# A change to a kernel

A Trainium2 kernel in Tile. Each change is traced through the code before it is run; then its result is given, and at the end why.

## The inputs

From the reference program:

~~~python
D_MODEL = 1024
BATCH = 1
SEQ = 1024
DEPTH = 2
CHUNK = 64
EPS = 1e-6
M_HEADS = 4
M_V = D_MODEL // 8
M_QK = M_V // 2
M_CONV = 4
G_HEADS = 4
G_V = D_MODEL // 16
G_QK = G_V // 2
G_RANK = 16
G_NORMALIZER = 16.0
R_HEADS = 4
R_V = D_MODEL // 16
R_QK = R_V // 2
ROPE_BASE = 10000.0
MAX_OFFSET = 4096
D_FF = 4 * D_MODEL
M_QK_W = M_HEADS * M_QK
M_V_W = M_HEADS * M_V
G_QK_W = G_HEADS * G_QK
G_V_W = G_HEADS * G_V
R_QK_W = R_HEADS * R_QK
R_V_W = R_HEADS * R_V
MIX = M_V_W + G_V_W + R_V_W
IN_SIZES = (M_QK_W, M_QK_W, M_V_W, M_HEADS, M_HEADS, M_V_W,
            G_QK_W, G_QK_W, G_V_W, G_RANK, G_V_W,
            R_QK_W, R_QK_W, R_V_W, R_V_W)
IN_COLS = sum(IN_SIZES)
kernel_name = 'hybrid_mlstm_gla_retention_sandwich'
_drawn_inputs = setup_inputs
def setup_inputs(seed: int = 0) -> dict:
    key = jax.random.key(seed)
    ks = jax.random.split(key, 20)
    f32 = jnp.float32
    def nrm(k, shape, scale):
        return jax.random.normal(k, shape, f32) * scale
    def gain(k, width):
        return 1.0 + nrm(k, (DEPTH, width), 0.02)
    x = nrm(ks[0], (BATCH, SEQ, D_MODEL), 1.0)
    offsets = jax.random.randint(ks[1], (BATCH, 1), 0, MAX_OFFSET, dtype=jnp.int32)
    positions = (offsets + jnp.arange(SEQ, dtype=jnp.int32)[None, :]).astype(jnp.int32)
    return {
        'x': x,
        'positions': positions,
        'norm_pre_mix': gain(ks[2], D_MODEL),
        'norm_post_mix': gain(ks[3], D_MODEL),
        'norm_pre_ffn': gain(ks[4], D_MODEL),
        'norm_post_ffn': gain(ks[5], D_MODEL),
        'w_in': nrm(ks[6], (DEPTH, D_MODEL, IN_COLS), D_MODEL ** -0.5),
        'mlstm_conv_w': nrm(ks[7], (DEPTH, M_CONV, 2 * M_QK_W), M_CONV ** -0.5),
        'mlstm_i_bias': nrm(ks[8], (DEPTH, M_HEADS), 0.1),
        'mlstm_f_bias': jnp.linspace(3.0, 6.0, M_HEADS, dtype=f32)[None, :] + nrm(ks[9], (DEPTH, M_HEADS), 0.1),
        'mlstm_norm': gain(ks[10], M_V_W),
        'gla_w_up': nrm(ks[11], (DEPTH, G_RANK, G_QK_W), G_RANK ** -0.5),
        'gla_gate_bias': nrm(ks[12], (DEPTH, G_QK_W), 0.1),
        'gla_norm': gain(ks[13], G_V_W),
        'ret_norm': gain(ks[14], R_V_W),
        'w_out': nrm(ks[15], (DEPTH, MIX, D_MODEL), MIX ** -0.5),
        'w_ff1': nrm(ks[16], (DEPTH, D_MODEL, D_FF), D_MODEL ** -0.5),
        'w_ff2': nrm(ks[17], (DEPTH, D_FF, D_MODEL), D_FF ** -0.5),
    }
def setup_inputs(seed=0):
    import zlib
    import numpy as np
    out = dict(_drawn_inputs(seed))
    spreads = {}
    factors = {'norm_pre_ffn': 2.846,
     'norm_post_ffn': 2.947,
     'mlstm_i_bias': 64.0,
     'mlstm_norm': 19.214,
     'gla_norm': 25.9,
     'ret_norm': 26.569,
     'norm_post_mix': 2.947}
    for name, (base, spread) in spreads.items():
        noise = np.random.default_rng([zlib.crc32(name.encode()), seed]).standard_normal(out[name].shape)
        drawn = base * np.exp(spread * noise) if base else spread * noise
        out[name] = __import__('jax').numpy.asarray(drawn.astype(out[name].dtype))
    for name, factor in factors.items():
        out[name] = (out[name] * factor).astype(out[name].dtype)
    return out
~~~

## The kernel

This version passes the check below. Parts that the changes do not touch are left out, as marked.

~~~python
import math
from contextlib import ExitStack
import numpy as np
import concourse.bass as bass
import concourse.tile as tile
from concourse import mybir
from concourse._compat import with_exitstack
F32 = mybir.dt.float32
F32R = mybir.dt.float32r
I32 = mybir.dt.int32
U8 = mybir.dt.uint8
AF = mybir.ActivationFunctionType
ALU = mybir.AluOpType
PSUM = bass.MemoryType.PSUM
DRAM = bass.MemoryType.DRAM
P = 128
D = 1024
T = 1024
DEPTH = 2
KT = D // P
NH = 2
TH = T // NH
NC = TH // P
QT = 256
EPS = 1e-6
DFF = 4 * D
LEVELS = (64, 32, 16, 8, 4, 2, 1)
VW = 516
BIG = 1e30
WPRIO = 6000
XPRIO = 8000
XLATE = 5800
EPRIO = 9000
NPRIO = 2500
RPRIO = 1500
PROWS = 114
@with_exitstack
def hybrid_trunk(ctx, tc, a, out):
    nc = tc.nc
    V, S, G, PE = nc.vector, nc.scalar, nc.gpsimd, nc.tensor
    cp = ctx.enter_context(tc.tile_pool(name="cp", bufs=1))
    wp = ctx.enter_context(tc.tile_pool(name="wp", bufs=3))
    up = ctx.enter_context(tc.tile_pool(name="up", bufs=16))
    accp = ctx.enter_context(tc.tile_pool(name="accp", bufs=8))
    tp = ctx.enter_context(tc.tile_pool(name="tp", bufs=4))
    np_ = ctx.enter_context(tc.tile_pool(name="np_", bufs=2))
    m1 = ctx.enter_context(tc.tile_pool(name="m1", bufs=1))
    m2 = ctx.enter_context(tc.tile_pool(name="m2", bufs=2))
    dr = ctx.enter_context(tc.tile_pool(name="dr", bufs=1, space=DRAM))
    pd = ctx.enter_context(tc.tile_pool(name="pd", bufs=2, space=PSUM))
    psc = ctx.enter_context(tc.tile_pool(name="psc", bufs=2, space=PSUM))
    pac = ctx.enter_context(tc.tile_pool(name="pac", bufs=3, space=PSUM))
    ptr = ctx.enter_context(tc.tile_pool(name="ptr", bufs=1, space=PSUM))
    dma = nc.sync.dma_start
    def after(later, earlier):
        tc.add_manual_dep(later.ins, earlier.ins.name,
                          mybir.DependencyInfo(mybir.DependencyClass.Sync, mybir.DependencyReason.DATA), reason="order")
    def behind(later, earlier):
        tc.add_manual_dep(later.ins, earlier.ins.name,
                          mybir.DependencyInfo(mybir.DependencyClass.NoSync, mybir.DependencyReason.DATA), reason="order")
    def const(name, shape, dt=F32):
        t = cp.tile(shape, dt, tag=name, name=name)
        dma(out=t, in_=a[name])
        return t
# ... lines 65 to 68 left out
    ones = cp.tile([P, P], F32, tag="ones", name="ones")
    G.memset(ones, 1.0)
    zeros = cp.tile([P, 1], F32, tag="zeros", name="zeros")
    G.memset(zeros, 0.0)
    epsc = cp.tile([P, 1], F32, tag="epsc", name="epsc")
    G.memset(epsc, EPS)
    onec = cp.tile([P, 1], F32, tag="onec", name="onec")
    G.memset(onec, 1.0)
    hD = [dr.tile([KT, P, TH], F32, tag=f"hD{h}", name=f"hD{h}") for h in range(NH)]
    pre_row = m1.tile([16, P], F32, tag="ge", name="pre_row", bufs=2)
    with tc.high_priority(offset=XPRIO):
        dma(out=pre_row, in_=a["norm_pre_mix"].rearrange("l (k p) -> (l k) p", p=P))
    prm = cp.tile([P, PROWS], F32, tag="prm", name="prm")
    pps = ptr.tile([P, 512], F32, tag="tr", name="pps0")
    PE.transpose(pps[:, 0:16], pre_row, ident[:16, :16])
    V.tensor_copy(out=prm[:, 0:16], in_=pps[:, 0:16])
    def load_params():
        prow = m1.tile([P, P], F32, tag="ge", name="prow", bufs=2)
        G.memset(prow, 0.0)
        for nm, r, n in (("norm_post_mix", 16, 16), ("norm_pre_ffn", 32, 16), ("norm_post_ffn", 48, 16),
                         ("mlstm_norm", 64, 8), ("gla_norm", 72, 4), ("ret_norm", 76, 4)):
            dma(out=prow[r:r + n, :], in_=a[nm].rearrange("l (k p) -> (l k) p", p=P))
        dma(out=prow[80:112, :], in_=a["mlstm_conv_w"].rearrange("l t (k p) -> (l t k) p", p=P))
        dma(out=prow[112:114, :], in_=a["gla_gate_bias"])
        pps = ptr.tile([P, 512], F32, tag="tr", name="pps1")
        PE.transpose(pps[:, 0:P], prow, ident)
        V.tensor_copy(out=prm[:, 16:PROWS], in_=pps[:, 16:PROWS])
    def pcol(l, key, i):
        if key == "mixn":
            c = 64 + 4 * l + i if i < 4 else 72 + 2 * l + i - 4 if i < 6 else 76 + 2 * l + i - 6
        elif key == "conv":
            c = 80 + 16 * l + i
        elif key == "gbias":
            c = 112 + l
        else:
            c = {"pre_mix": 0, "post_mix": 16, "pre_ffn": 32, "post_ffn": 48}[key] + 8 * l + i
        return prm[:, c:c + 1]
    ibs = cp.tile([4, DEPTH], F32, tag="ibs", name="ibs")
    fbs = cp.tile([4, DEPTH], F32, tag="fbs", name="fbs")
    ib = [ibs[:, l:l + 1] for l in range(DEPTH)]
    fb = [fbs[:, l:l + 1] for l in range(DEPTH)]
    def load_small():
        with nc.allow_non_contiguous_dma(reason="16 biases"):
            dma(out=ibs, in_=a["mlstm_i_bias"].rearrange("l h -> h l"))
            dma(out=fbs, in_=a["mlstm_f_bias"].rearrange("l h -> h l"))
    cosD = dr.tile([P, T], F32, tag="cosD", name="cosD")
    sinD = dr.tile([P, T], F32, tag="sinD", name="sinD")
    def rotary(hold):
        TWO_PI = 2.0 * math.pi
# ... lines 118 to 121 left out
        MAGIC = 12582912.0
        PI_LO = float(np.nextafter(np.float32(math.pi), np.float32(0)))
        halfpi = cp.tile([P, 1], F32, tag="halfpi", name="halfpi")
        G.memset(halfpi, math.pi / 2)
        posi = a["positions"]
        for s0 in range(0, T, 512):
            pi = accp.tile([P, 512], I32, tag="acc", name=f"pi{s0}")
            dma(out=pi, in_=posi[0:1, s0:s0 + 512].to_broadcast([P, 512]))
            ang = accp.tile([P, 512], F32, tag="acc", name=f"ang{s0}")
# ... lines 131 to 133 left out
            kk = accp.tile([P, 512], F32, tag="acc", name=f"kk{s0}")
# ... lines 135 to 139 left out
            sn = accp.tile([P, 512], F32, tag="acc", name=f"sn{s0}")
# ... lines 141 to 144 left out
            cs = accp.tile([P, 512], F32, tag="acc", name=f"cs{s0}")
# ... lines 146 to 149 left out
    cb = cp.tile([P, 768], F32, tag="c_b", name="c_b")
    lmask, dm, gin = cb[:, 0:128], cb[:, 128:640], cb[:, 640:768]
    lvm = cp.tile([P, len(LEVELS) * 64], U8, tag="lvm", name="lvm")
    def load_masks():
        dma(out=cb, in_=a["c_b"])
        lvf = m1.tile([P, len(LEVELS) * 64], F32, tag="mqk", name="lvf")
        dma(out=lvf, in_=a["c_lvm"])
        V.tensor_copy(out=lvm, in_=lvf)
    def zeroed(name, shape):
        t = cp.tile(shape, F32, tag=name, name=name)
        G.memset(t, 0.0)
        return t
# ... lines 162 to 169 left out
    def tick():
        for g in list(side):
            g[2] += g[1]
            while g[2] >= 1 and g in side:
                g[2] -= 1
                if next(g[0], 0) == 0:
                    side.remove(g)
    def beside(gen, rate=1.0, due=0.0):
        g = [gen, rate, due]
        side.append(g)
        return g
    def flush(*gs):
        for g in gs:
            if g in side:
                side.remove(g)
                for _ in g[0]:
                    pass
    def wslot(src, n, name, prio=WPRIO, loads=None):
        with tc.high_priority(offset=prio):
            raw = wp.tile([P, 4, 272], F32, tag="raw", name=f"r_{name}")
            ld = dma(out=raw[:, :, :n], in_=src.rearrange("(k p) c -> p k c", p=P))
            if loads:
                behind(ld, loads[-1])
                loads.append(ld)
            hi = wp.tile([P, 4, 272], F32R, tag="whi", name=f"h_{name}")
            lo = wp.tile([P, 4, 272], F32R, tag="wlo", name=f"l_{name}")
            S.copy(out=hi[:, :, :n], in_=raw[:, :, :n])
            V.tensor_tensor(out=lo[:, :, :n], in0=raw[:, :, :n], in1=hi[:, :, :n].bitcast(F32), op=ALU.subtract)
        return hi, lo
    def mm3(ps, ah, al, bh, bl, start, stop):
        PE.matmul(ps, al, bh, start=start, stop=False)
        PE.matmul(ps, ah, bl, start=False, stop=False)
        PE.matmul(ps, ah, bh, start=False, stop=stop)
    def split(src, name):
        hi = up.tile([P, TH], F32R, tag="uh", name=f"uh_{name}")
        lo = up.tile([P, TH], F32R, tag="ul", name=f"ul_{name}")
        S.copy(out=hi, in_=src)
        V.tensor_tensor(out=lo, in0=src, in1=hi.bitcast(F32), op=ALU.subtract)
        return hi, lo
    def fm_group(w, u, evac, name):
        nk = w.shape[0] // 512
        sl = [wslot(w[512 * k:512 * (k + 1), :], 256, f"{name}_{k}") for k in range(nk)]
        ps = [pd.tile([P, 512], F32, tag="d", name=f"d_{name}_{m}") for m in range(2)]
        for k in range(nk):
            for m in range(2):
                for j in range(4):
                    uh, ul = u[4 * k + j]
                    mm3(ps[m], sl[k][0][:, j, m * P:(m + 1) * P], sl[k][1][:, j, m * P:(m + 1) * P],
                        uh, ul, k == 0 and j == 0, k == nk - 1 and j == 3)
                if k == nk - 1:
                    with tc.high_priority(offset=EPRIO):
                        rest = evac(m, ps[m])
                    if rest:
                        with tc.high_priority(offset=RPRIO):
                            rest()
                tick()
    def tm_group(w, u, evac, name, sl=None):
        n = w.shape[1]
        if sl is None:
            sl = [wslot(w[512 * k:512 * (k + 1), :], n, f"{name}_{k}") for k in range(2)]
        for c in range(NC):
            ps = pd.tile([P, 512], F32, tag="d", name=f"d_{name}_{c}")
            for kt in range(KT):
                uh, ul = u[kt]
                cs = slice(c * P, (c + 1) * P)
                wh, wl = sl[kt // 4]
                mm3(ps[:, :n], uh[:, cs], ul[:, cs], wh[:, kt % 4, :n], wl[:, kt % 4, :n], kt == 0, kt == KT - 1)
            with tc.high_priority(offset=EPRIO):
                evac(c, ps)
            tick()
    def sumsq_add(ss, sq, first, eng=V):
        if first:
            return sq
        eng.tensor_tensor(out=ss, in0=ss, in1=sq, op=ALU.add)
        return ss
    def newton(r, v, t):
        S.activation(out=t, in_=r, func=AF.Square)
        V.scalar_tensor_tensor(out=v, in0=v, scalar=-0.5, in1=t, op0=ALU.mult, op1=ALU.mult)
        V.scalar_tensor_tensor(out=r, in0=v, scalar=1.5, in1=r, op0=ALU.add, op1=ALU.mult)
    def rstd_of(ss, name):
        return rstd_end(rstd_begin(ss, name), ss, name)
    def rstd_begin(ss, name):
        ps = psc.tile([P, 512], F32, tag="sc", name=f"nps_{name}")
        PE.matmul(ps, ones, ss, start=True, stop=True)
        return ps
    def rstd_end(ps, ss, name):
        v = np_.tile([P, TH], F32, tag="nt", name=f"nv_{name}", bufs=3)
        r = ss
        S.activation(out=r, in_=ps, func=AF.Ln, scale=1.0 / D, bias=epsc)
        V.tensor_scalar(out=v, in0=ps, scalar1=1.0 / D, scalar2=EPS, op0=ALU.mult, op1=ALU.add)
        S.activation(out=r, in_=r, func=AF.Exp, scale=-0.5)
        newton(r, v, ps)
        return r
    def square_sum(tiles, name):
        ss = None
        for kt in range(KT):
            if kt == 0:
                ss = np_.tile([P, TH], F32, tag="ss", name=f"ss_{name}", bufs=3)
                S.activation(out=ss, in_=tiles[0], func=AF.Square)
            else:
                sq = np_.tile([P, TH], F32, tag="nt", name=f"sq_{name}_{kt}", bufs=3)
                S.activation(out=sq, in_=tiles[kt], func=AF.Square)
                (V if kt >= KT - 3 else G).tensor_tensor(out=ss, in0=ss, in1=sq, op=ALU.add)
        return ss
    def pre_norm(h, l, key, name):
        ss = square_sum(h, name)
        return pre_norm_end(h, rstd_of(ss, name), l, key, name)
    def pre_norm_end(h, r, l, key, name):
        u = []
        for kt in range(KT):
            w = np_.tile([P, TH], F32, tag="nt", name=f"w_{name}_{kt}", bufs=3)
            V.scalar_tensor_tensor(out=w, in0=h[kt], scalar=pcol(l, key, kt), in1=r, op0=ALU.mult, op1=ALU.mult)
            u.append(split(w, f"{name}_{kt}"))
        return u
    def post_norm(half, acc, ss, l, key, name, store):
        return post_norm_end(half, acc, rstd_of(ss, name), l, key, name, store)
    def post_norm_end(half, acc, r, l, key, name, store):
        for kt in range(KT):
            hl = tp.tile([P, TH], F32, tag="hl", name=f"hl_{name}_{kt}", bufs=2)
            dma(out=hl, in_=hD[half][kt])
            V.tensor_tensor(out=acc[kt], in0=acc[kt], in1=r, op=ALU.mult)
            V.scalar_tensor_tensor(out=acc[kt], in0=acc[kt], scalar=pcol(l, key, kt), in1=hl, op0=ALU.mult, op1=ALU.add)
            if store:
                dma(out=hD[half][kt], in_=acc[kt])
        return acc
    class Proj:
        def __init__(self, l, half):
            n = f"{l}{half}"
            self.l, self.half, self.n = l, half, n
            self.fm = dr.tile([8, P, TH], F32, tag=f"pf{n}", name=f"pf{n}")
            self.v = dr.tile([TH, D], F32, tag=f"pv{n}", name=f"pv{n}")
            self.gate = dr.tile([8, P, TH], F32, tag=f"pg{n}", name=f"pg{n}")
            self.y = dr.tile([8, P, TH], F32, tag=f"py{n}", name=f"py{n}")
            self.gi = dr.tile([2, 2, 4, QT], F32, tag=f"gi{n}", name=f"gi{n}")
            self.gst = m2.tile([P, NC, 80], F32, tag="gst", name=f"gst{n}")
            G.memset(self.gst, 0.0)
    def gate_evac(pj, t0, silu, rr=None):
        def f(m, ps):
            t = t0 + m
            nm = f"g{pj.n}_{t}"
            x = tp.tile([P, TH], F32, tag="tmp", name=f"gx_{nm}")
# ... lines 311 to 314 left out
            z = tp.tile([P, TH], F32, tag="tmp", name=f"gz_{nm}")
# ... lines 316 to 327 left out
    def in_groups(pj, u, rn=(None, None), sl=None):
        l = pj.l
        rr, rc = rn
        w = a["w_in"][l]
        def fm(c0, t0):
            def ev(m, ps):
                x = tp.tile([P, TH], F32, tag="tmp", name=f"px{pj.n}_{t0 + m}")
                if rr is None:
                    S.copy(out=x, in_=ps)
                else:
                    V.tensor_tensor(out=x, in0=ps, in1=rr, op=ALU.mult)
                dma(out=pj.fm[t0 + m], in_=x)
            return lambda: fm_group(w[:, c0:c0 + 256], u, ev, f"in{pj.n}_{c0}")
        def tm(c0, c1, v0, extra=(), sl=None):
            def ev(c, ps):
                x = tp.tile([P, 256], F32, tag="tmp", name=f"pv{pj.n}_{c0}_{c}")
                if rc is None:
                    S.copy(out=x, in_=ps[:, :256])
                else:
                    S.mul(out=x, in_=ps[:, :256], mul=rc(c))
                dma(out=pj.v[c * P:(c + 1) * P, v0:v0 + 256], in_=x)
                for d0, s0, n in extra:
                    if rc is None:
                        V.tensor_copy(out=pj.gst[:, c, d0:d0 + n], in_=ps[:, s0:s0 + n])
                    else:
                        S.mul(out=pj.gst[:, c, d0:d0 + n], in_=ps[:, s0:s0 + n], mul=rc(c))
            return lambda: tm_group(w[:, c0:c1], u, ev, f"in{pj.n}_{c0}", sl)
        def gate(c0, t0, silu):
            return lambda: fm_group(w[:, c0:c0 + 256], u, gate_evac(pj, t0, silu, rr), f"in{pj.n}_{c0}")
        main = [tm(768, 1032, 256, ((0, 256, 4), (32, 260, 4)), sl),
                tm(1800, 2072, 512, ((64, 256, 16),)),
                fm(0, 0), fm(256, 2),
                tm(512, 768, 0),
                fm(1544, 4), fm(2328, 6),
                tm(2584, 2840, 768)]
        gates = [gate(1032, 0, False), gate(1288, 2, False), gate(2072, 4, True), gate(2840, 6, True)]
        return main, gates
    mcar = [None]
    def neg_softplus(x, e, name):
        S.activation(out=e, in_=x, func=AF.Abs)
        S.activation(out=e, in_=e, func=AF.Exp, scale=-1.0)
        S.activation(out=e, in_=e, func=AF.Ln, bias=onec[:x.shape[0]])
        V.scalar_tensor_tensor(out=x, in0=x, scalar=0.0, in1=e, op0=ALU.min, op1=ALU.subtract)
    def mixer(pj, prev, q):
        l, half = pj.l, pj.half
# ... lines 373 to 380 left out
        ps = ptr.tile([P, 512], F32, tag="tr", name=f"rt{nm}")
        for c in range(2):
            PE.transpose(ps[:80, c * P:(c + 1) * P], pj.gst[:, c0 + c, :], ident)
        st = m1.tile([36, QT], F32, tag="st", name=f"st{nm}")
        G.memset(st, 0.0)
        it = st[0:4, :]
        V.tensor_scalar(out=it, in0=ps[0:4, :QT], scalar1=ib[l], scalar2=None, op0=ALU.add)
        lf = m1.tile([4, QT], F32, tag="lf", name=f"lf{nm}")
        V.tensor_scalar(out=lf, in0=ps[32:36, :QT], scalar1=fb[l], scalar2=None, op0=ALU.add)
        gw = m1.tile([16, QT + P], F32, tag="ga", name=f"ga{nm}")
        dma(out=gw[:, QT:], in_=a["gla_w_up"][l])
        V.tensor_copy(out=gw[:, :QT], in_=ps[64:80, :QT])
        b = m1.tile([4, QT], F32, tag="b", name=f"b{nm}")
# ... lines 394 to 397 left out
        m = m2.tile([4, QT + 1], F32, tag="m", name=f"m{nm}")
# ... lines 399 to 402 left out
        V.tensor_tensor_scan(out=m[:, 1:], data0=lf, data1=it, initial=m[:, 0:1], op0=ALU.add, op1=ALU.max)
        mcar[0] = m
        gi = m1.tile([4, 2, QT], F32, tag="gi", name=f"gi{nm}")
        V.tensor_tensor(out=gi[:, 0, :], in0=m[:, 1:], in1=b, op=ALU.subtract)
        gv = gi.rearrange("h g (c t) -> h g c t", c=2)
        V.tensor_tensor(out=gv[:, 1], in0=m[:, 0:QT].rearrange("h (c t) -> h c t", c=2)[:, :, 0:1].to_broadcast([4, 2, P]),
                        in1=gv[:, 0], op=ALU.subtract)
        S.activation(out=gi[:, 1, :], in_=gi[:, 1, :], func=AF.Exp)
        dma(out=pj.gi[q].rearrange("g h t -> h g t"), in_=gi)
        V.tensor_tensor(out=it, in0=it, in1=b, op=ALU.subtract)
        S.activation(out=st[32:36, :], in_=m[:, 1:], func=AF.Exp, scale=-1.0)
        yield
        yield
        ps = ptr.tile([P, 512], F32, tag="tr", name=f"st{nm}")
        for c in range(2):
            PE.transpose(ps[:, c * 36:(c + 1) * 36], st[:, c * P:(c + 1) * P], ident[:36, :36])
        gT = m1.tile([P, 2, 36], F32, tag="gT", name=f"gT{nm}")
        V.tensor_copy(out=gT, in_=ps[:, :72].rearrange("p (c k) -> p c k", c=2))
        yield
        cv = m1.tile([P, 4, QT + 4], F32, tag="cv", name=f"cv{nm}")
        src = pj.fm.rearrange("k p t -> p k t")
# ... lines 424 to 431 left out
        mqk = m1.tile([P, 4, QT], F32, tag="mqk", name=f"mqk{nm}")
# ... lines 433 to 441 left out
        S.activation(out=z, in_=mqk, func=AF.Abs)
        S.activation(out=z, in_=z, func=AF.Exp, scale=-1.0)
        S.activation(out=z, in_=z, func=AF.Ln, bias=onec)
        V.scalar_tensor_tensor(out=z, in0=mqk, scalar=0.0, in1=z, op0=ALU.min, op1=ALU.subtract)
        S.activation(out=z, in_=z, func=AF.Exp)
        V.tensor_tensor(out=mqk[:, 0:2, :], in0=mqk[:, 0:2, :], in1=z[:, 0:2, :], op=ALU.mult)
        V.scalar_tensor_tensor(out=mqk[:, 2:4, :], in0=mqk[:, 2:4, :], scalar=64 ** -0.5, in1=z[:, 2:4, :], op0=ALU.mult, op1=ALU.mult)
        yield
        gqk = m1.tile([P, 2, QT], F32, tag="gqk", name=f"gqk{nm}")
        dma(out=gqk, in_=src[:, 4:6, t0:t0 + QT])
        gq, gk = gqk[:, 0, :], gqk[:, 1, :]
        V.tensor_scalar(out=gq, in0=gq, scalar1=float(np.float32(32 ** -0.5)), scalar2=None, op0=ALU.mult)
        ps = psc.tile([P, 512], F32, tag="sc", name=f"la{nm}")
        PE.matmul(ps[:, :QT], gw[:, QT:], gw[:, :QT], start=True, stop=True)
        la = m1.tile([P, QT], F32, tag="qe", name=f"la{nm}")
        S.activation(out=la, in_=ps[:, :QT], func=AF.Identity, bias=pcol(l, "gbias", 0))
        ge = m1.tile([P, QT], F32, tag="ge", name=f"ge{nm}", bufs=2)
        neg_softplus(la, ge, nm)
        B = m1.tile([P, QT], F32, tag="B", name=f"B{nm}")
# ... lines 461 to 464 left out
        def level_operands(li, s):
# ... lines 466 to 468 left out
            e = m1.tile([P, QT], F32, tag="ge", name=f"e{nm}_{s}", bufs=2)
# ... lines 470 to 480 left out
        qk = m1.tile([P, QT], F32, tag="ge", name=f"qk{nm}", bufs=2)
        V.tensor_tensor(out=qk, in0=gq, in1=gk, op=ALU.mult)
        ready = level_operands(0, LEVELS[0])
        yield
        ps = psc.tile([P, 512], F32, tag="sc", name=f"dd{nm}")
        for c in range(2):
            PE.matmul(ps[:, 4 * c:4 * c + 4], qk[:, c * P:(c + 1) * P], hsel, start=True, stop=True)
        dd = m1.tile([P, 8], F32, tag="dd", name=f"dd{nm}")
        V.tensor_copy(out=dd, in_=ps[:, :8])
        Pg = m1.tile([P, 2, 4, P], F32, tag="Pg", name=f"Pg{nm}")
        Pg8 = Pg.rearrange("p c h t -> p (c h) t")
        G.tensor_tensor(out=Pg8, in0=ident.unsqueeze(1).to_broadcast([P, 8, P]), in1=dd.unsqueeze(2).to_broadcast([P, 8, P]), op=ALU.mult)
        yield
        for li, s in enumerate(LEVELS):
# ... lines 495 to 497 left out
            ps = psc.tile([P, 512], F32, tag="sc", name=f"gs{nm}_{s}")
# ... lines 499 to 507 left out
        E1 = m1.tile([P, QT], F32, tag="E1", name=f"E1{nm}")
        S.activation(out=E1, in_=B, func=AF.Exp, scale=1.0 / 16.0)
        kd = m1.tile([P, QT], F32, tag="kd", name=f"kd{nm}")
        Bc = B.rearrange("p (c t) -> p c t", c=2)
        V.tensor_tensor(out=kd.rearrange("p (c t) -> p c t", c=2), in0=Bc[:, :, P - 1:P].to_broadcast([P, 2, P]), in1=Bc, op=ALU.subtract)
        S.activation(out=kd, in_=kd, func=AF.Exp, scale=1.0 / 16.0)
        V.tensor_tensor(out=kd, in0=kd, in1=gk, op=ALU.mult)
        qe = m1.tile([P, QT], F32, tag="qe", name=f"qe{nm}")
        V.tensor_tensor(out=qe, in0=gq, in1=E1, op=ALU.mult)
        yield
        rqk = m1.tile([P, 2, QT], F32, tag="rqk", name=f"rqk{nm}")
        dma(out=rqk, in_=src[:, 6:8, t0:t0 + QT])
        ct = m1.tile([P, 2, QT], F32, tag="k2", name=f"ct{nm}", bufs=3)
        g0 = half * TH + t0
        dma(out=ct[:, 0, :], in_=cosD[:, g0:g0 + QT])
        dma(out=ct[:, 1, :], in_=sinD[:, g0:g0 + QT])
        rot = m1.tile([P, 2, QT], F32, tag="k2", name=f"rot{nm}", bufs=3)
        V.stream_shuffle(out=rot, in_=rqk, mask=[(i + 16) % 32 for i in range(32)])
        V.tensor_tensor(out=rqk, in0=rqk, in1=ct[:, 0:1, :].to_broadcast([P, 2, QT]), op=ALU.mult)
        V.tensor_tensor(out=rot, in0=rot, in1=ct[:, 1:2, :].to_broadcast([P, 2, QT]), op=ALU.mult)
        V.tensor_tensor(out=rqk, in0=rqk, in1=rot, op=ALU.add)
        yield
        for c in range(2):
# ... lines 531 to 533 left out
            vt = m2.tile([P, 1028], F32, tag="vt", name=f"vt{cn}")
# ... lines 535 to 538 left out
            Gb = m1.tile([P, 4, P], F32, tag="k2", name=f"Gb{cn}", bufs=3)
            dma(out=Gb, in_=pj.gi[q, 0][:, cs].unsqueeze(0).to_broadcast([P, 4, P]))
            isb = m1.tile([P, 2, P], F32, tag="isb", name=f"isb{cn}")
# ... lines 542 to 547 left out
            psm = psc.tile([P, 512], F32, tag="sc", name=f"ms{cn}")
            for r in range(2):
                PE.matmul(psm[:, r * 256:(r + 1) * 256], mqk[:, 2 + r, cs], Qm[:, 2 * r:2 * r + 2, :], start=True, stop=True)
            E = m1.tile([P, 4, P], F32, tag="E", name=f"E{cn}", bufs=3)
            wk = m2.tile([P, 4], F32, tag="wk", name=f"wk{cn}")
# ... lines 553 to 558 left out
            qi = m1.tile([P, 2, P], F32, tag="qi", name=f"qi{cn}")
# ... lines 560 to 562 left out
            for r in range(2):
                pn = pac.tile([P, 512], F32, tag="ac", name=f"mn{cn}_{r}")
# ... lines 565 to 570 left out
            ps = ptr.tile([P, 512], F32, tag="tr", name=f"mk{cn}")
            for r in range(2):
                PE.transpose(ps[:, r * P:(r + 1) * P], mqk[:, 2 + r, cs], ident)
            kw = m1.tile([P, 4, 64], F32, tag="kt_", name=f"kw{cn}")
# ... lines 575 to 579 left out
            for r in range(2):
                ps = (psc if r else ptr).tile([P, 512], F32, tag="sc" if r else "tr", name=f"mu{cn}_{r}")
# ... lines 582 to 587 left out
            psr = psc.tile([P, 512], F32, tag="sc", name=f"rs{cn}")
            PE.matmul(psr, rqk[:, 1, cs], Qr, start=True, stop=True)
            Pr = m1.tile([P, 4, P], F32, tag="E", name=f"Pr{cn}", bufs=3)
            V.tensor_tensor(out=Pr, in0=psr.rearrange("p (h t) -> p h t", h=4), in1=dm.rearrange("p (h t) -> p h t", h=4), op=ALU.mult)
            qg = m1.tile([P, P], F32, tag="qg", name=f"qg{cn}")
            V.tensor_tensor(out=qg, in0=rqk[:, 0, cs], in1=gin, op=ALU.mult)
            yield
            gr = pac.tile([P, 512], F32, tag="ac", name=f"gr{cn}")
# ... lines 596 to 602 left out
            ps = ptr.tile([P, 512], F32, tag="tr", name=f"gk{cn}")
            PE.transpose(ps[:, 0:P], kd[:, cs], ident)
            PE.transpose(ps[:, P:2 * P], rqk[:, 1, cs], ident)
            kt_ = m1.tile([P, 2, P], F32, tag="kt_", name=f"kt{cn}")
# ... lines 607 to 610 left out
            ps = ptr.tile([P, 512], F32, tag="tr", name=f"gu{cn}")
# ... lines 612 to 620 left out
            sst = m2.tile([P, 12], F32, tag="sst", name=f"sst{cn}")
            y = [m2.tile([P, 4, P], F32, tag="yt", name=f"y{cn}{g}") for g in range(2)]
            rd = m2.tile([P, 8], F32, tag="rd", name=f"rd{cn}")
# ... lines 624 to 637 left out
            sc = m2.tile([P, 12], F32, tag="scl", name=f"scl{cn}")
# ... lines 639 to 651 left out
            for g in range(2):
                gt = m1.tile([P, 4, P], F32, tag="k2", name=f"gt{cn}{g}", bufs=3)
                dma(out=gt, in_=pj.gate.rearrange("k p t -> p k t")[:, 4 * g:4 * g + 4, tok:tok + P])
                ps = ptr.tile([P, 512], F32, tag="tr", name=f"yp{cn}{g}")
# ... lines 656 to 660 left out
    def mixer_tiles(n):
        ts_ = []
        for tag in ("mqk", "cv", "Pg"):
            t = m1.tile([P, 2, TH], F32, tag=tag, name=f"o{n}_{tag}")
            ts_ += [t[:, 0, :], t[:, 1, :]]
        for tag in ("gqk", "rqk"):
            t = m1.tile([P, TH], F32, tag=tag, name=f"o{n}_{tag}")
            ts_.append(t)
        return ts_
    def load_y(pj):
        n = pj.n
        y = []
        for kt in range(KT):
            hi = up.tile([P, TH], F32R, tag="uh", name=f"uh_y{n}_{kt}")
            lo = up.tile([P, TH], F32R, tag="ul", name=f"ul_y{n}_{kt}")
            dma(out=lo.bitcast(F32), in_=pj.y[kt])
            S.copy(out=hi, in_=lo.bitcast(F32))
            V.tensor_tensor(out=lo, in0=lo.bitcast(F32), in1=hi.bitcast(F32), op=ALU.subtract)
            y.append((hi, lo))
        return y
    def out_proj(pj, y, tiles=None):
        l, n = pj.l, pj.n
        acc = []
        ss = np_.tile([P, TH], F32, tag="ss", name=f"sso{n}", bufs=3)
        for g in range(4):
            def ev(m, ps):
                kt = 2 * g + m
                t = tiles[kt] if tiles else accp.tile([P, TH], F32, tag="acc", name=f"o{n}_{kt}")
                S.copy(out=t, in_=ps)
                acc.append(t)
                return lambda: block_sq(ss, t, tp.tile([P, TH], F32, tag="tmp", name=f"bo{n}_{kt}"), kt)
            fm_group(a["w_out"][l][:, 256 * g:256 * (g + 1)], y, ev, f"out{n}_{g}")
        return acc, ss
    def block_sq(ss, src, sq, kt):
        if kt == 0:
            S.activation(out=ss, in_=src, func=AF.Square)
        else:
            S.activation(out=sq, in_=src, func=AF.Square)
            V.tensor_tensor(out=ss, in0=ss, in1=sq, op=ALU.add)
    def ffn_steps(l, half, u, late=False, done=None):
        n = f"{l}{half}"
        st = {"acc": [None] * KT, "ss": None}
        hid = {}
        NCH = DFF // 512
        def f1(c, g):
            def ev(m, ps):
                f = 2 * g + m
                nm = f"hid{n}_{c}_{f}"
                r = tp.tile([P, TH], F32, tag="tmp", name=f"r_{nm}")
                S.activation(out=r, in_=ps, func=AF.Relu)
                hi = up.tile([P, TH], F32R, tag="uh", name=f"h_{nm}")
                lo = up.tile([P, TH], F32R, tag="ul", name=f"l_{nm}")
                S.activation(out=hi, in_=r, func=AF.Square)
                G.tensor_tensor(out=r, in0=r, in1=r, op=ALU.mult)
                V.tensor_tensor(out=lo, in0=r, in1=hi.bitcast(F32), op=ALU.subtract)
                hid[(c, f)] = (hi, lo)
            col = 512 * c + 256 * g
            fm_group(a["w_ff1"][l][:, col:col + 256], u, ev, f"f1{n}_{c}_{g}")
        def scratch(kt):
            if not late:
                return np_.tile([P, TH], F32, tag="nt", name=f"bf{n}_{kt}", bufs=3)
            return tp.tile([P, TH], F32, tag="tmp", name=f"bf{n}_{kt}")
        def f2(c, g):
            def ev(m, ps):
                kt = 2 * g + m
                if c == 0:
                    t = accp.tile([P, TH], F32, tag="acc", name=f"f{n}_{kt}")
                    V.tensor_copy(out=t, in_=ps)
                    st["acc"][kt] = t
                else:
                    t = st["acc"][kt]
                    V.tensor_tensor(out=t, in0=t, in1=ps, op=ALU.add)
                if c == NCH - 1:
                    if kt == 0:
                        st["ss"] = np_.tile([P, TH], F32, tag="ss", name=f"ssf{n}", bufs=3)
                    def rest():
                        sq = scratch(kt)
                        if done and kt == KT - 1:
                            S.activation(out=sq, in_=t, func=AF.Square)
                            st["last"] = sq
                        else:
                            block_sq(st["ss"], t, sq, kt)
                        if done:
                            done(kt, t)
                    return rest
            fm_group(a["w_ff2"][l][512 * c:512 * (c + 1), 256 * g:256 * (g + 1)], [hid[(c, f)] for f in range(4)], ev, f"f2{n}_{c}_{g}")
        steps = [lambda: f1(0, 0), lambda: f1(0, 1)]
        for c in range(NCH):
            if c + 1 < NCH:
                steps.append(lambda c=c: f1(c + 1, 0))
            if c + 2 == NCH:
                steps.append(lambda c=c: f1(c + 1, 1))
            for g in range(4):
                steps.append(lambda c=c, g=g: f2(c, g))
            if c + 2 < NCH:
                steps.append(lambda c=c: f1(c + 1, 1))
        return steps, st
    def run(steps):
        for s in steps:
            s()
    def mix(pj, prev):
        for q in range(2):
            yield from mixer(pj, prev, q)
    x_last = []
    def x_in(h, sl=None):
        u = [(up.tile([P, TH], F32R, tag="uh", name=f"uh_x{h}_{kt}"), up.tile([P, TH], F32R, tag="ul", name=f"ul_x{h}_{kt}"))
             for kt in range(KT)]
        rr = np_.tile([P, TH], F32, tag="ss", name=f"xrr{h}", bufs=3)
        gst = pj[0, h].gst
        rc = lambda c: gst[:, c, 8:9]
        xs, loads = [], []
        for c in range(NC):
            pool, tag = ((m1, "cv"), (m1, "Pg"), (m1, "mqk"), (m2, "vt"))[c]
            xt = pool.tile([P, D], F32, tag=tag, name=f"xin{h}_{c}")
# ... lines 775 to 784 left out
        def chunk(c):
# ... lines 786 to 789 left out
            ps = [pool.tile([P, 512], F32, tag=tag, name=f"xps{n}_{g}") for g in range(2)]
# ... lines 791 to 799 left out
            st = m2.tile([P, 12], F32, tag="sst", name=f"xst{n}")
            for g in range(2):
                junk = np_.tile([P, 512], F32, tag="nt", name=f"xsq{n}_{g}", bufs=3)
# ... lines 803 to 809 left out
            for g in range(2):
                w = m1.tile([P, 4, P], F32, tag="k2", name=f"xrw{n}_{g}", bufs=3)
# ... lines 812 to 818 left out
        def rows():
            rb = ptr.tile([P, 512], F32, tag="tr", name=f"xrb{h}")
            for c in range(NC):
                mm = PE.matmul(rb[:, c * P:(c + 1) * P], rc(c).to_broadcast([P, P]), ident, start=True, stop=True)
                behind(mm, xps[-1])
            V.tensor_copy(out=rr, in_=rb)
        return u, (rr, rc), rows
    pj = {(0, half): Proj(0, half) for half in range(NH)}
    sl0 = []
    u0, rn0, rows0 = x_in(0, sl0)
    ffn = {}
    def mix_norms(l, half, acc, ss, res, gap):
        for _ in range(gap[0]):
            yield 1
        n = f"pm{l}{half}"
        ps = rstd_begin(ss, n)
        with tc.high_priority(offset=NPRIO):
            h = post_norm_end(half, acc, rstd_end(ps, ss, n), l, "post_mix", n, True)
            n = f"uf{l}{half}"
            ss = square_sum(h, n)
        for _ in range(gap[1]):
            yield 1
        ps = rstd_begin(ss, n)
        with tc.high_priority(offset=NPRIO):
            res["u"] = pre_norm_end(h, rstd_end(ps, ss, n), l, "pre_ffn", n)
        res["h"] = h
    def ffn_norms(l, half, st, res, gap):
        for _ in range(gap[0]):
            yield 1
        n = f"pf{l}{half}"
        ps = rstd_begin(st["ss"], n)
        with tc.high_priority(offset=NPRIO):
            h = post_norm_end(half, st["acc"], rstd_end(ps, st["ss"], n), l, "post_ffn", n, l + 1 < DEPTH)
            if l + 1 < DEPTH:
                n = f"u{l + 1}{half}"
                ss = square_sum(h, n)
        for _ in range(gap[1]):
            yield 1
        if l + 1 == DEPTH:
            yield from final(half, h)
            return
        ps = rstd_begin(ss, n)
        with tc.high_priority(offset=NPRIO):
            res["u"] = pre_norm_end(h, rstd_end(ps, ss, n), l + 1, "pre_mix", n)
    def final(half, h):
        for c in range(NC):
            ot = m1.tile([P, D], F32, tag="Pg" if c % 2 else "cv", name=f"ot{half}_{c}")
            for g in range(2):
                ps = psc.tile([P, 512], F32, tag="sc", name=f"ops{half}_{c}_{g}")
                for j in range(4):
                    PE.transpose(ps[:, j * P:(j + 1) * P], h[4 * g + j][:, c * P:(c + 1) * P], ident)
                if g:
                    V.tensor_copy(out=ot[:, 512:], in_=ps)
                else:
                    S.copy(out=ot[:, :512], in_=ps)
            r0 = half * TH + c * P
            dma(out=out[0, r0:r0 + P, :], in_=ot)
            yield 1
    def residual_tokens(h, ht):
        for c in range(NC):
            if c < 2:
                t = m2.tile([P, D], F32, tag="vt", name=f"ht{c}")
                ht[c][:] = [t[:, 0:512], t[:, 512:D]]
            else:
                ht[c][:] = [m1.tile([P, 512], F32, tag=("k2", "E")[c - 2], name=f"ht{c}_{g}", bufs=3) for g in range(2)]
            for g in range(2):
                ps = psc.tile([P, 512], F32, tag="sc", name=f"hps{c}_{g}")
                for j in range(4):
                    PE.transpose(ps[:, j * P:(j + 1) * P], h[4 * g + j][:, c * P:(c + 1) * P], ident)
                S.copy(out=ht[c][g], in_=ps)
                yield 1
    def last_norm(l, ht):
        bank = [[None] * NC, [None] * NC]
        src = [[None] * NC, [None] * NC]
        def done(kt, t):
            g, j = divmod(kt, 4)
            S.mul(out=t, in_=t, mul=pcol(l, "post_ffn", kt))
            for c in range(NC):
                if j == 0:
                    pool, tag = ((pac, "ac"), (pac, "ac"), (pac, "ac"), (ptr, "tr"))[c] if g == 0 else \
                        ((psc, "sc"), (psc, "sc"), (pac, "ac"), (pac, "ac"))[c]
                    bank[g][c] = pool.tile([P, 512], F32, tag=tag, name=f"fin{g}_{c}")
                PE.transpose(bank[g][c][:, j * P:(j + 1) * P], t[:, c * P:(c + 1) * P], ident)
                if j == 3:
                    if g == 0:
                        src[g][c] = tp.tile([P, 512], F32, tag="tmp", name=f"fins{c}")
                        S.copy(out=src[g][c], in_=bank[g][c])
                    else:
                        src[g][c] = bank[g][c]
        def finish(half, ss, last):
            ps = ptr.tile([P, 512], F32, tag="tr", name="fss")
            for c in range(NC):
                PE.matmul(ps[:, c:c + 1], ss[:, c * P:(c + 1) * P], ones[:, 0:1], start=c == 0, stop=False)
            for c in range(NC):
                PE.matmul(ps[:, c:c + 1], last[:, c * P:(c + 1) * P], ones[:, 0:1], start=False, stop=c == NC - 1)
            v = m2.tile([P, NC], F32, tag="sst", name="fv")
            r = m2.tile([P, NC], F32, tag="scl", name="fr")
            V.tensor_scalar(out=v, in0=ps[:, 0:NC], scalar1=1.0 / D, scalar2=EPS, op0=ALU.mult, op1=ALU.add)
            S.activation(out=r, in_=v, func=AF.Ln)
            S.activation(out=r, in_=r, func=AF.Exp, scale=-0.5)
            newton(r, v, ps[:, 8:8 + NC])
            for c in range(NC):
                r0 = half * TH + c * P
                for g in range(2):
                    o = ht[c][g]
                    V.scalar_tensor_tensor(out=o, in0=src[g][c], scalar=r[:, c:c + 1], in1=o, op0=ALU.mult, op1=ALU.add)
                    dma(out=out[0, r0:r0 + P, 512 * g:512 * (g + 1)], in_=o)
        return done, finish
    AFTER, NEXT = 2, 9
    PARTS = 81
    main, gates = in_groups(pj[0, 0], u0, rn0, sl0)
    load_small()
    run(main[:2])
    rows0()
    load_params()
# ... lines 934 to 936 left out
    with tc.high_priority(offset=500):
        rotary(x_last[-1])
    run(main[2:6])
    m = beside(mix(pj[0, 0], None), 1.25)
    run(main[6:])
    m[1] = 1.0
    run(gates)
    m[1] = 1.55
    main, gates = in_groups(pj[0, 1], u1, rn1)
    run(main)
    run(gates[:1])
    flush(m)
    y = load_y(pj[0, 0])
    m = beside(mix(pj[0, 1], pj[0, 0]), PARTS / 140)
    o = out_proj(pj[0, 0], y)
    r = {}
    g = beside(mix_norms(0, 0, *o, r, (AFTER, 6)))
    run(gates[1:])
    flush(g)
    steps, st = ffn_steps(0, 0, r["u"])
    run(steps)
    flush(m)
    y = load_y(pj[0, 1])
    g = beside(ffn_norms(0, 0, st, r, (AFTER, NEXT)))
    o = out_proj(pj[0, 1], y, mixer_tiles("01"))
    flush(g)
    pj[1, 0] = Proj(1, 0)
    main, gates = in_groups(pj[1, 0], r["u"])
    g = beside(mix_norms(0, 1, *o, r, (AFTER, NEXT)))
    run(main)
    flush(g)
    m = beside(mix(pj[1, 0], None), PARTS / 130)
    run(gates)
    steps, st = ffn_steps(0, 1, r["u"])
    run(steps)
    flush(m)
    y = load_y(pj[1, 0])
    g = beside(ffn_norms(0, 1, st, r, (AFTER, NEXT)))
    o = out_proj(pj[1, 0], y, mixer_tiles("10"))
    flush(g)
    pj[1, 1] = Proj(1, 1)
    main, gates = in_groups(pj[1, 1], r["u"])
    g = beside(mix_norms(1, 0, *o, r, (AFTER, NEXT)))
    run(main)
    flush(g)
    m = beside(mix(pj[1, 1], pj[1, 0]), PARTS / 112)
    run(gates)
    steps, st = ffn_steps(1, 0, r["u"], late=True)
    run(steps[:-8])
    flush(m)
    o = out_proj(pj[1, 1], load_y(pj[1, 1]), mixer_tiles("11"))
    g = beside(mix_norms(1, 1, *o, r, (AFTER, 8)))
    run(steps[-8:])
    flush(g)
    ht = [[None, None] for c in range(NC)]
    g = [beside(residual_tokens(r["h"], ht)), beside(ffn_norms(1, 0, st, r, (3, 4)), 0.5)]
    done, finish = last_norm(1, ht)
    steps, st = ffn_steps(1, 1, r["u"], done=done)
    run(steps)
    flush(*g)
    finish(1, st["ss"], st["last"])
def _constants():
    p = np.arange(P)
# ... lines 1000 to 1019 left out
_INS = ["x", "positions", "norm_pre_mix", "norm_post_mix", "norm_pre_ffn", "norm_post_ffn", "w_in",
        "mlstm_conv_w", "mlstm_i_bias", "mlstm_f_bias", "mlstm_norm", "gla_w_up", "gla_gate_bias",
        "gla_norm", "ret_norm", "w_out", "w_ff1", "w_ff2"]
def _build(arrays):
    import concourse.bacc as _bacc
    nc = _bacc.Bacc("TRN2", target_bir_lowering=False, num_devices=1, dynamic_dma_scratch_size=1024)
    aps = {}
    for name, arr in arrays.items():
        aps[name] = nc.dram_tensor(f"in_{name}_dram", arr.shape, mybir.dt.from_np(arr.dtype), kind="ExternalInput").ap()
    out = nc.dram_tensor("out_0_dram", (1, T, D), F32, kind="ExternalOutput").ap()
    with tile.TileContext(nc) as tc:
        hybrid_trunk(tc, aps, out)
    return nc
def kernel(**inputs):
    from concourse.bass_utils import run_bass_kernel_spmd as _run
    arrays = {n: np.ascontiguousarray(inputs[n]) for n in _INS}
    arrays.update(_constants())
    nc = _build(arrays)
    r = _run(nc, [{f"in_{n}_dram": v for n, v in arrays.items()}], core_ids=[0])
    return r.results[0]["out_0_dram"]
~~~

## The check

Each version is built for the chip and then run in the instruction-level simulator with its race detector on. The run must end, and the outputs must be finite and agree with the reference within bounds. A version can fail by a data race, a semaphore race, a deadlock, NaN or inf, wrong values, a read of memory that it has not written, or a refusal by the build. The simulator fills memory that was never written with NaN and refuses most reads of bytes that still belong to an earlier tile. Tile gives a tile its slot at its first write; tiles of one tag take their slots in the order in which the code first writes them, while other ready work may be reordered; a deadlock over slots is found when the kernel is built. The race detector takes semaphore waits and drains, with what follows from them, as order. Queue order serves between TensorE's matmuls and transposes, except in the row-tile case below; on another engine it does not order a compute instruction's write after an earlier compute instruction's read, whatever the distance. It also counts as data races, when nothing orders them, two engines on one PSUM bank and 32-partition quadrant, reads included; two matmuls from different row tiles of one tiling mode into one bank and quadrant; and two Pool instructions in which different Q7 cores both read or both write the same 16 partitions, the cores being counted from each operand's start partition. A wait on an engine's compute instruction covers its earlier compute instructions. Most reads of SBUF or PSUM bytes last written under another tensor's name are refused, padding included.

## Change 1, to the kernel above

~~~diff
--- before.py
+++ after.py
@@ -37,7 +37,19 @@
 @with_exitstack
 def hybrid_trunk(ctx, tc, a, out):
     nc = tc.nc
-    V, S, G, PE = nc.vector, nc.scalar, nc.gpsimd, nc.tensor
+    V, S, G = nc.vector, nc.scalar, nc.gpsimd
+    dense = [None]
+    anchor = [None]
+    class Tensor:
+        def placed(self, i):
+            if anchor[0] is not None:
+                behind(i, anchor[0])
+            return i
+        def matmul(self, *args, **kw):
+            return self.placed(nc.tensor.matmul(*args, **kw))
+        def transpose(self, *args, **kw):
+            return self.placed(nc.tensor.transpose(*args, **kw))
+    PE = Tensor()
     cp = ctx.enter_context(tc.tile_pool(name="cp", bufs=1))
     wp = ctx.enter_context(tc.tile_pool(name="wp", bufs=3))
     up = ctx.enter_context(tc.tile_pool(name="up", bufs=16))
@@ -172,8 +184,10 @@
             g[2] += g[1]
             while g[2] >= 1 and g in side:
                 g[2] -= 1
+                anchor[0] = dense[0]
                 if next(g[0], 0) == 0:
                     side.remove(g)
+                anchor[0] = None
     def beside(gen, rate=1.0, due=0.0):
         g = [gen, rate, due]
         side.append(g)
@@ -197,14 +211,14 @@
             V.tensor_tensor(out=lo[:, :, :n], in0=raw[:, :, :n], in1=hi[:, :, :n].bitcast(F32), op=ALU.subtract)
         return hi, lo
     def mm3(ps, ah, al, bh, bl, start, stop):
-        PE.matmul(ps, al, bh, start=start, stop=False)
-        PE.matmul(ps, ah, bl, start=False, stop=False)
-        PE.matmul(ps, ah, bh, start=False, stop=stop)
-    def split(src, name):
+        nc.tensor.matmul(ps, al, bh, start=start, stop=False)
+        nc.tensor.matmul(ps, ah, bl, start=False, stop=False)
+        dense[0] = nc.tensor.matmul(ps, ah, bh, start=False, stop=stop)
+    def split(src, name, eng=V):
         hi = up.tile([P, TH], F32R, tag="uh", name=f"uh_{name}")
         lo = up.tile([P, TH], F32R, tag="ul", name=f"ul_{name}")
         S.copy(out=hi, in_=src)
-        V.tensor_tensor(out=lo, in0=src, in1=hi.bitcast(F32), op=ALU.subtract)
+        eng.tensor_tensor(out=lo, in0=src, in1=hi.bitcast(F32), op=ALU.subtract)
         return hi, lo
     def fm_group(w, u, evac, name):
         nk = w.shape[0] // 512
@@ -279,7 +293,7 @@
         for kt in range(KT):
             w = np_.tile([P, TH], F32, tag="nt", name=f"w_{name}_{kt}", bufs=3)
             V.scalar_tensor_tensor(out=w, in0=h[kt], scalar=pcol(l, key, kt), in1=r, op0=ALU.mult, op1=ALU.mult)
-            u.append(split(w, f"{name}_{kt}"))
+            u.append(split(w, f"{name}_{kt}", G if kt in (1, 3, 5) else V))
         return u
     def post_norm(half, acc, ss, l, key, name, store):
         return post_norm_end(half, acc, rstd_of(ss, name), l, key, name, store)
@@ -348,7 +362,7 @@
                 dma(out=pj.v[c * P:(c + 1) * P, v0:v0 + 256], in_=x)
                 for d0, s0, n in extra:
                     if rc is None:
-                        V.tensor_copy(out=pj.gst[:, c, d0:d0 + n], in_=ps[:, s0:s0 + n])
+                        S.copy(out=pj.gst[:, c, d0:d0 + n], in_=ps[:, s0:s0 + n])
                     else:
                         S.mul(out=pj.gst[:, c, d0:d0 + n], in_=ps[:, s0:s0 + n], mul=rc(c))
             return lambda: tm_group(w[:, c0:c1], u, ev, f"in{pj.n}_{c0}", sl)
@@ -744,16 +758,11 @@
                             done(kt, t)
                     return rest
             fm_group(a["w_ff2"][l][512 * c:512 * (c + 1), 256 * g:256 * (g + 1)], [hid[(c, f)] for f in range(4)], ev, f"f2{n}_{c}_{g}")
-        steps = [lambda: f1(0, 0), lambda: f1(0, 1)]
+        steps = [lambda c=c, g=g: f1(c, g) for c in range(2) for g in range(2)]
         for c in range(NCH):
-            if c + 1 < NCH:
-                steps.append(lambda c=c: f1(c + 1, 0))
-            if c + 2 == NCH:
-                steps.append(lambda c=c: f1(c + 1, 1))
-            for g in range(4):
-                steps.append(lambda c=c, g=g: f2(c, g))
+            steps += [lambda c=c, g=g: f2(c, g) for g in range(4)]
             if c + 2 < NCH:
-                steps.append(lambda c=c: f1(c + 1, 1))
+                steps += [lambda c=c, g=g: f1(c + 2, g) for g in range(2)]
         return steps, st
     def run(steps):
         for s in steps:
@@ -861,19 +870,19 @@
         with tc.high_priority(offset=NPRIO):
             res["u"] = pre_norm_end(h, rstd_end(ps, ss, n), l + 1, "pre_mix", n)
     def final(half, h):
-        for c in range(NC):
-            ot = m1.tile([P, D], F32, tag="Pg" if c % 2 else "cv", name=f"ot{half}_{c}")
-            for g in range(2):
+        for g in range(2):
+            for c in range(NC):
+                ot = m1.tile([P, 512], F32, tag=("Pg", "cv", "mqk", "Pg")[c], name=f"ot{half}_{c}_{g}")
                 ps = psc.tile([P, 512], F32, tag="sc", name=f"ops{half}_{c}_{g}")
                 for j in range(4):
                     PE.transpose(ps[:, j * P:(j + 1) * P], h[4 * g + j][:, c * P:(c + 1) * P], ident)
-                if g:
-                    V.tensor_copy(out=ot[:, 512:], in_=ps)
+                if c % 2:
+                    V.tensor_copy(out=ot, in_=ps)
                 else:
-                    S.copy(out=ot[:, :512], in_=ps)
-            r0 = half * TH + c * P
-            dma(out=out[0, r0:r0 + P, :], in_=ot)
-            yield 1
+                    S.copy(out=ot, in_=ps)
+                r0 = half * TH + c * P
+                dma(out=out[0, r0:r0 + P, 512 * g:512 * (g + 1)], in_=ot)
+                yield 1
     def residual_tokens(h, ht):
         for c in range(NC):
             if c < 2:
@@ -924,7 +933,7 @@
                     V.scalar_tensor_tensor(out=o, in0=src[g][c], scalar=r[:, c:c + 1], in1=o, op0=ALU.mult, op1=ALU.add)
                     dma(out=out[0, r0:r0 + P, 512 * g:512 * (g + 1)], in_=o)
         return done, finish
-    AFTER, NEXT = 2, 9
+    AFTER, NEXT = 2, 10
     PARTS = 81
     main, gates = in_groups(pj[0, 0], u0, rn0, sl0)
     load_small()
@@ -947,12 +956,14 @@
     run(gates[:1])
     flush(m)
     y = load_y(pj[0, 0])
-    m = beside(mix(pj[0, 1], pj[0, 0]), PARTS / 140)
+    m = beside(mix(pj[0, 1], pj[0, 0]), 0.45)
     o = out_proj(pj[0, 0], y)
+    m[1] = 0.0
     r = {}
     g = beside(mix_norms(0, 0, *o, r, (AFTER, 6)))
     run(gates[1:])
     flush(g)
+    m[1] = (PARTS - 7) / 112
     steps, st = ffn_steps(0, 0, r["u"])
     run(steps)
     flush(m)
@@ -962,7 +973,7 @@
     flush(g)
     pj[1, 0] = Proj(1, 0)
     main, gates = in_groups(pj[1, 0], r["u"])
-    g = beside(mix_norms(0, 1, *o, r, (AFTER, NEXT)))
+    g = beside(mix_norms(0, 1, *o, r, (4, 12)))
     run(main)
     flush(g)
     m = beside(mix(pj[1, 0], None), PARTS / 130)
@@ -976,7 +987,7 @@
     flush(g)
     pj[1, 1] = Proj(1, 1)
     main, gates = in_groups(pj[1, 1], r["u"])
-    g = beside(mix_norms(1, 0, *o, r, (AFTER, NEXT)))
+    g = beside(mix_norms(1, 0, *o, r, (4, 12)))
     run(main)
     flush(g)
     m = beside(mix(pj[1, 1], pj[1, 0]), PARTS / 112)
@@ -984,12 +995,14 @@
     steps, st = ffn_steps(1, 0, r["u"], late=True)
     run(steps[:-8])
     flush(m)
-    o = out_proj(pj[1, 1], load_y(pj[1, 1]), mixer_tiles("11"))
-    g = beside(mix_norms(1, 1, *o, r, (AFTER, 8)))
-    run(steps[-8:])
+    y = load_y(pj[1, 1])
+    run(steps[-8:-7])
+    o = out_proj(pj[1, 1], y, mixer_tiles("11"))
+    g = beside(mix_norms(1, 1, *o, r, (1, 8)))
+    run(steps[-7:])
     flush(g)
     ht = [[None, None] for c in range(NC)]
-    g = [beside(residual_tokens(r["h"], ht)), beside(ffn_norms(1, 0, st, r, (3, 4)), 0.5)]
+    g = [beside(residual_tokens(r["h"], ht)), beside(ffn_norms(1, 0, st, r, (AFTER, NEXT)))]
     done, finish = last_norm(1, ht)
     steps, st = ffn_steps(1, 1, r["u"], done=done)
     run(steps)
~~~

### Trace

**Step 1. Hunks in order.**
- `PE` becomes a wrapper. Inside a tick, each side `matmul`/`transpose` gets `behind(i, anchor[0])`, a NoSync edge.
- `tick` sets and clears `anchor`.
- `mm3` calls `nc.tensor` directly and stores `dense[0]`.
- `split` takes an engine. `pre_norm_end` sends kt 1, 3, 5 to `G` (tags `uh`, `ul`, `nt`).
- The `gst` copy moves from V to S.
- FFN order: two chunks of `f1` ahead, so more `uh`/`ul` are live.
- `final`: g is the outer loop, 512-wide `ot` in tags `Pg`, `cv`, `mqk`, `Pg`.
- NEXT becomes 10; mixer rates and gaps change; one `f2` step moves before the last `out_proj`; the tail `ffn_norms` gap becomes (2, 10) at rate 1.

**Step 2. Do the wrapper's names and returns hold?** `behind` is defined after the class but is a closure looked up at call time. `placed` returns the instruction, so `behind(mm, xps[-1])` in `rows` still gets an object with `.ins`. `dense[0]` holds the third matmul of `mm3`, whose handle is of the kind `rows` already passes to `behind`. `anchor` is None outside `tick`, so `flush`, `rows0` and `done` add no edge. Left-out lines might call another method of `PE`; every printed call is `matmul` or `transpose`.

**Step 3. Can the new edges form a cycle?** Each edge runs from a dense matmul already traced to a later side instruction, so edges alone cannot cycle. A cycle needs a dense matmul that waits for a slot freed only by side work traced after it. Dense matmuls wait for `pd` (freed by evac), weight slots and `up` slots; evacs wait for `tmp`, `acc`, `uh`/`ul` or mixer tiles. The place where side work frees those is the tail `acc` tiles, taken next.

**Step 4. Tail `acc` slots, counted.** `ffn_norms(1,0)` at rate 1 with gap (2, 10):
- nexts 1 and 2 yield;
- next 3 does the norm and the first gap yield;
- next 12 is the tenth;
- next 13 is `final` g=0, c=0;
- 16 is g=0, c=3;
- 17 to 20 are g=1.

The FFN starts with four `f1` groups, each nk=2 by m=2, which makes 16 ticks. Then `f2(0,0)` m=0 writes `f11_0` before tick 17. All g=0 transposes, the last readers of `h[0..3]`, are traced by tick 16, so four of eight `acc` slots can free. `f11_0` to `f11_3` come before ticks 17, 18, 19, 20 and take those four. `f11_4` comes before tick 21, after the g=1 reads of tick 20. The anchors of ticks 17 to 20 are the matmuls of `f2(0,0)` and `f2(0,1)`, whose `pd` slots depend at most on the evacs of `f11_0` and `f11_1`. The count is exact, with no tile to spare, and the order is feasible as written.

**Step 5. `ot` against `r["h"]`.** `mixer_tiles("11")` occupies `mqk`, `cv`, `Pg` with one buffer each, and `residual_tokens` reads them. That generator yields eight times at rate 1, so its reads are traced by tick 8; `pre_norm_end` was flushed earlier. `ot` is first written at tick 13. The c=3 tile reuses `Pg` after the c=0 output DMA, which is traced three ticks earlier. Each `ot` is [P, 512], fully written, then stored to `512 * g`; the eight pieces cover every row and column of half 0.

**Step 6. `uh`/`ul`, 16 buffers.** First trip: u 8, chunks 0 and 1 give 8, total 16. Middle: `f1(c+2)` comes after all four `f2(c)` steps, so chunk c's four free first. Last: `f1(7)` precedes `f2(6)`. The list has 4+32+12=48 steps and its last eight are `f2(6,*)`, `f2(7,*)`. At `load_y(pj[1,1])`, u has had its last read in `f1(7)`: hid 6 and 7 (8) plus y (8) make 16. Then `mix_norms(1,1)` with gap (1, 8) writes u at next 10 of 14 ticks; y is done with `out_proj`. The (4, 12) gaps end at next 17 of the 32 ticks of `main`: in_groups' u plus new u are 16, with the old y gone. `ffn_norms` with (2, 10) ends at next 13 of `out_proj`'s 16 ticks, where y plus u make 16. All fit.

**Step 7. Paused mixer and DRAM reads.** At rate 0.45 over 16 ticks the mixer gets seven nexts, then rate 0 during `gates[1:]`. Is `pj.gate` read before it is written? The `gt` load sits at the end of each chunk, far past seven nexts, and resumes only after `flush(g)`. `pj.fm`, `pj.v` and `gst` come from `main`, already run. `rstd_begin` needs one `sc` buffer of two while the mixer is paused; what the left-out level lines hold across a yield is not shown, though the printed `dd` tile is consumed before its yield.

**Step 8. `ss` and `tmp`.** In the tail, `sso11`, `ss_uf11` and `ssf10` are three, which is the buffer count. `fins` holds four `tmp` from kt=3 of `f2(7)`; no `f1` evac follows, and `scratch` uses `nt` since `late` is false there.

**Step 9. Engines.** The GpSimd `split` reads `w` and `hi` and writes `lo`, all SBUF and all starting at partition 0, so each Q7 core keeps its own 16 partitions. The Trainium skill bars GpSimd from PSUM; no operand is there. The output dtype is F32R, as V's is, and `lo` is written under that name before `mm3` reads it. WAR on the `nt` slots crosses engines and gets Tile's semaphores. The skill lists ScalarE as able to read PSUM, so `S.copy` into `gst` is legal; with `S.copy(out=x)` both readers of that bank now sit on one engine.

**Step 10. Values.** `f2` still accumulates c=0 to 7 in order; lambdas bind c and g by default. `f2(6,0)` ahead of `out_proj` touches different accumulators (`acc` against mixer tiles).

**Step 11. Weighing.** No fault is found on the printed lines. The riskiest new access is the write of `f11_0` to an `acc` slot while `final` still reads `h[4..7]`; the g-outer loop with `NEXT = 10` closes it, freeing four slots by tick 16. Remaining doubt lies in the builder's slot deadlock under the added edges and in left-out mixer lines. The version is expected to pass.

Verdict before the run: it passes the check (chance of passing: 82 in 100).

### Result

The version passed the check. It also gave the right result on a Trainium2 chip.

## Why change 1 passed

A near version deadlocked:

~~~text
DeadlockException: Deadlock detected!
Tile f11_0_18238 (needed by I-18239, InstTensorCopy from kernel.py::742) is waiting for a slot of tag 'acc' of pool 'accp' (bufs=8); all of that tag's slots are held by f10_0_14655, f10_1_14669, f10_2_14699, f10_3_14719, f10_4_14752, f10_5_14766, f10_6_14794, f10_7_14819.
Tile d_f211_0_1_0_18260 (needed by I-18262, InstMatmult from kernel.py::214) is waiting for a slot of tag 'd' of pool 'pd' (bufs=2); all of that tag's slots are held by d_f211_0_0_0_18224, d_f211_0_0_1_18225.
[cut]
~~~

From that version to this one:

~~~diff
--- before.py
+++ after.py
@@ -759,14 +759,9 @@
                     return rest
             fm_group(a["w_ff2"][l][512 * c:512 * (c + 1), 256 * g:256 * (g + 1)], [hid[(c, f)] for f in range(4)], ev, f"f2{n}_{c}_{g}")
-        steps = [lambda: f1(0, 0), lambda: f1(0, 1)]
+        steps = [lambda c=c, g=g: f1(c, g) for c in range(2) for g in range(2)]
         for c in range(NCH):
-            if c + 1 < NCH:
-                steps.append(lambda c=c: f1(c + 1, 0))
-            if c + 2 == NCH:
-                steps.append(lambda c=c: f1(c + 1, 1))
-            for g in range(4):
-                steps.append(lambda c=c, g=g: f2(c, g))
+            steps += [lambda c=c, g=g: f2(c, g) for g in range(4)]
             if c + 2 < NCH:
-                steps.append(lambda c=c: f1(c + 1, 1))
+                steps += [lambda c=c, g=g: f1(c + 2, g) for g in range(2)]
         return steps, st
     def run(steps):
@@ -876,17 +871,17 @@
             res["u"] = pre_norm_end(h, rstd_end(ps, ss, n), l + 1, "pre_mix", n)
     def final(half, h):
-        for c in range(NC):
-            ot = m1.tile([P, D], F32, tag="Pg" if c % 2 else "cv", name=f"ot{half}_{c}")
-            for g in range(2):
+        for g in range(2):
+            for c in range(NC):
+                ot = m1.tile([P, 512], F32, tag=("Pg", "cv", "mqk", "Pg")[c], name=f"ot{half}_{c}_{g}")
                 ps = psc.tile([P, 512], F32, tag="sc", name=f"ops{half}_{c}_{g}")
                 for j in range(4):
                     PE.transpose(ps[:, j * P:(j + 1) * P], h[4 * g + j][:, c * P:(c + 1) * P], ident)
-                if g:
-                    V.tensor_copy(out=ot[:, 512:], in_=ps)
+                if c % 2:
+                    V.tensor_copy(out=ot, in_=ps)
                 else:
-                    S.copy(out=ot[:, :512], in_=ps)
+                    S.copy(out=ot, in_=ps)
+                r0 = half * TH + c * P
+                dma(out=out[0, r0:r0 + P, 512 * g:512 * (g + 1)], in_=ot)
                 yield 1
-            r0 = half * TH + c * P
-            dma(out=out[0, r0:r0 + P, :], in_=ot)
     def residual_tokens(h, ht):
         for c in range(NC):
@@ -1008,5 +1003,5 @@
     flush(g)
     ht = [[None, None] for c in range(NC)]
-    g = [beside(residual_tokens(r["h"], ht)), beside(ffn_norms(1, 0, st, r, (6, 16)))]
+    g = [beside(residual_tokens(r["h"], ht)), beside(ffn_norms(1, 0, st, r, (AFTER, NEXT)))]
     done, finish = last_norm(1, ht)
     steps, st = ffn_steps(1, 1, r["u"], done=done)
~~~

The tightest place is the tail. `f11_0` needs an `accp` slot while `f10_0` to `f10_7` hold all eight, and `final`'s transposes are the last reads of those tiles. The wrapper's `behind(i, anchor[0])` keeps each transpose behind the dense matmul traced just before its tick.

In this version four `f1` groups give 16 ticks. `ffn_norms(1, 0, st, r, (AFTER, NEXT))` with 2 and 10 starts `final` at next 13. With `for g in range(2):` outermost, nexts 13 to 16 finish every read of `h[0..3]`. Four slots can therefore free before `f11_0` is written ahead of tick 17, and nexts 17 to 20 release the rest before `f11_4`.

The near version has three `f1` groups before `f2(0,0)`, so `f11_0` comes before tick 13, but gap `(6, 16)` starts `final` only at next 23. Its transposes then stand behind matmuls that need `pd` slots held by `d_f211_0_0_0` and `d_f211_0_0_1`, whose evacuation waits for `acc`. The message shows those holders and `d_f211_0_1_0` waiting. The message shows the eight holders; that a slot stays held until its tile's last access, here a read, is how Tile releases a tile, and neither the message nor the check states it. The original kernel had no anchor, so its transposes could move ahead.

The trace in hindsight. The forecast was right, and step 4 decided it: 16 ticks before `f2(0,0)`, `final` at next 13, g=0 done at next 16, `f11_4` before tick 21. All of this recounts. The other counts hold too: 48 steps, u at next 10 of 14, next 17 of 32, next 13 of 16, and seven mixer nexts. The result settles the doubt of step 11 about a slot deadlock under the added edges. It also settles, for this build, step 7's doubt about left-out level lines holding `sc` buffers. Step 2 rested in part on unseen `PE` calls and on `xps`.

To carry over. When side work is pinned behind dense matmuls, count in ticks when it makes its last read of each tile whose slot the dense evacuations need. Compare that with the tick of the first new write, and check that loop order frees the earliest slots first.
